# A change to a kernel

A Trainium2 kernel in raw Bass. Each change is traced through the code before it is run; then its result is given, and at the end why.

## The inputs

From the reference program:

~~~python
D_MODEL = 1024
BATCH = 1
SEQ = 2048
DEPTH = 1
DEC_BATCH = 8
DEC_SEQ = 8
PAST_LEN = 16384
PAGE_SIZE = 128
N_MEM = 256
MIX_WIDTH = 2 * D_MODEL
ML_WIDTH = D_MODEL
ML_HEADS = 4
ML_HEAD_DIM = ML_WIDTH // ML_HEADS
CONV_CH = D_MODEL // 2
CONV_K = 3
XA_WIDTH = D_MODEL // 2
XA_HEADS = 4
XA_HEAD_DIM = XA_WIDTH // XA_HEADS
CHUNK = 64
EPS = 1e-6
IN_SIZES = [ML_WIDTH] * 5 + [ML_HEADS, ML_HEADS] + [CONV_CH] * 4 + [XA_WIDTH] * 2
IN_COLS = sum(IN_SIZES)
kernel_name = "hybrid_mlstm_shortconv_memxattn_step"
_drawn_inputs = setup_inputs
def setup_inputs(seed: int = 0) -> dict:
    key = jax.random.key(seed)
    ks = jax.random.split(key, 20)
    nrm = jax.random.normal
    f32 = jnp.float32
    x_prompt = nrm(ks[0], (BATCH, SEQ, D_MODEL), f32)
    x_sample = nrm(ks[1], (DEC_BATCH, DEC_SEQ, D_MODEL), f32)
    state_mlstm_C = 0.05 * nrm(ks[2], (DEPTH, DEC_BATCH, ML_HEADS, ML_HEAD_DIM, ML_HEAD_DIM), f32)
    state_mlstm_n = 0.5 * nrm(ks[3], (DEPTH, DEC_BATCH, ML_HEADS, ML_HEAD_DIM), f32)
    state_mlstm_m = jax.random.uniform(ks[4], (DEPTH, DEC_BATCH, ML_HEADS), f32, 0.0, 4.0)
    state_conv = 0.5 * nrm(ks[5], (DEPTH, DEC_BATCH, CONV_K - 1, CONV_CH), f32)
    cache_mem_k = nrm(ks[6], (DEPTH, DEC_BATCH, N_MEM, XA_HEADS, XA_HEAD_DIM), f32)
    cache_mem_v = nrm(ks[7], (DEPTH, DEC_BATCH, N_MEM, XA_HEADS, XA_HEAD_DIM), f32)
    mem_prompt = nrm(ks[8], (BATCH, N_MEM, D_MODEL), f32)
    g_norm = 1.0 + 0.05 * nrm(ks[9], (DEPTH, D_MODEL), f32)
    w_in = nrm(ks[10], (DEPTH, D_MODEL, IN_COLS), f32) * D_MODEL ** -0.5
    forget_bias = jnp.tile(jnp.linspace(3.0, 6.0, ML_HEADS, dtype=f32), (DEPTH, 1))
    b_if = jnp.concatenate([0.1 * nrm(ks[11], (DEPTH, ML_HEADS), f32),
                            forget_bias + 0.1 * nrm(ks[12], (DEPTH, ML_HEADS), f32)], axis=-1)
    g_head = 1.0 + 0.05 * nrm(ks[13], (DEPTH, ML_WIDTH), f32)
    conv_w = nrm(ks[14], (DEPTH, CONV_K, CONV_CH), f32) * CONV_K ** -0.5
    conv_b = 0.02 * nrm(ks[15], (DEPTH, CONV_CH), f32)
    g_mem = 1.0 + 0.05 * nrm(ks[16], (DEPTH, D_MODEL), f32)
    w_mem_kv = nrm(ks[17], (DEPTH, D_MODEL, 2 * XA_WIDTH), f32) * D_MODEL ** -0.5
    w_out = nrm(ks[18], (DEPTH, MIX_WIDTH, D_MODEL), f32) * MIX_WIDTH ** -0.5
    g_final = 1.0 + 0.05 * nrm(ks[19], (D_MODEL,), f32)
    return {"x_prompt": x_prompt, "x_sample": x_sample,
            "state_mlstm_C": state_mlstm_C, "state_mlstm_n": state_mlstm_n,
            "state_mlstm_m": state_mlstm_m, "state_conv": state_conv,
            "cache_mem_k": cache_mem_k, "cache_mem_v": cache_mem_v,
            "mem_prompt": mem_prompt,
            "g_norm": g_norm, "w_in": w_in, "b_if": b_if, "g_head": g_head,
            "conv_w": conv_w, "conv_b": conv_b, "g_mem": g_mem, "w_mem_kv": w_mem_kv,
            "w_out": w_out, "g_final": g_final}
def setup_inputs(seed=0):
    import zlib
    import numpy as np
    out = dict(_drawn_inputs(seed))
    spreads = {}
    factors = {'g_head': 2.912, 'conv_b': 8.0, 'cache_mem_k': 3.737, 'cache_mem_v': 2.917}
    for name, (base, spread) in spreads.items():
        noise = np.random.default_rng([zlib.crc32(name.encode()), seed]).standard_normal(out[name].shape)
        drawn = base * np.exp(spread * noise) if base else spread * noise
        out[name] = __import__('jax').numpy.asarray(drawn.astype(out[name].dtype))
    for name, factor in factors.items():
        out[name] = (out[name] * factor).astype(out[name].dtype)
    return out
~~~

## The kernel

This version passes the check below. Parts that the changes do not touch are left out, as marked.

~~~python
from contextlib import ExitStack
import concourse.bass as bass
from concourse import mybir
F32 = mybir.dt.float32
F32R = mybir.dt.float32r
ALU = mybir.AluOpType
ACT = mybir.ActivationFunctionType
AX = mybir.AxisListType
P = 128
D = 1024
KD = D // P
T = 2048
DB, DT = 8, 8
TS = DB * DT
TT = T + TS
NT = T // P
H = 4
HD = 256
XD = 128
CC = 512
NM = 256
EPS = 1e-6
MASKED = -1e30
XA_SCALE = XD ** -0.5
K_SCALE = HD ** -0.5
COL_QK, COL_TM, COL_IF, COL_CV = 0, 2048, 5120, 5128
COL_XA = COL_CV + 4 * CC
KM = 8
SQ = 32
WORK_PARTS = [(0, 1024), (1024, 1536), (1536, 2048)]
class Semaphores:
    def __init__(self, nc, stage):
        self.nc, self.made, self.stage = nc, {}, stage
    def __getitem__(self, name):
        if name not in self.made:
            self.made[name] = self.nc.alloc_semaphore(f"{name}_{self.stage}")
        return self.made[name]
def wait(eng, sem, value):
    if isinstance(value, int) and value <= 0:
        return
    eng.wait_ge(sem, value)
def layer(nc, x_prompt, x_sample, st_C, st_n, st_m, st_conv, mem_k, mem_v, mem_prompt,
          g_norm, w_in, b_if, g_head, conv_w, conv_b, g_mem, w_mem_kv, w_out, g_final,
          y_prompt, y_sample, C_prompt, n_prompt, m_prompt, conv_prompt, mk_prompt, mv_prompt,
          C_sample, n_sample, m_sample, conv_sample):
    ctx = ExitStack()
    with ctx:
        S, X, M = (Semaphores(nc, stage) for stage in ("proj", "attend", "recur"))
        ctx.enter_context(nc.allow_non_contiguous_dma(reason="small states and gates change their layout"))
        def dram(name, shape):
            return nc.dram_tensor(name, shape, F32, kind="Internal").ap()
        def sb(c, name, shape, dt=F32, side="left"):
            return c.enter_context(nc.sbuf_tensor(name, shape, dt, side=side))
        w = dict(
            qk=dram("scr_qk", (16, P, TT)), xa=dram("scr_xa", (8, P, TT)), vo=dram("scr_vo", (16, P, TS)), vob=dram("scr_vob", (3, T // SQ, SQ, SQ, SQ)), z=dram("scr_z", (8, P, TT)),
            yc=dram("scr_yc", (4, P, TT)), acc=dram("scr_acc", (TT + TS, D)),
            gate=dram("scr_gate", (16, TT)), negr=dram("scr_negr", (H, TT)),
            a=dram("scr_a", (H, TT)), g=dram("scr_g", (H, TT)), ws=dram("scr_ws", (H, TT)),
            em=dram("scr_em", (H, TT)), last=dram("scr_last", (2, H * NT)), mprev=dram("scr_mprev", (H * NT,)),
            mkT=dram("scr_mkT", (P, H, NM)),
            wc=dram("scr_wc", (H * NT + H * DB,)))
        bank = [ctx.enter_context(nc.psum_tensor(f"bank{i}", [P, 512], F32)) for i in range(8)]
        ident = sb(ctx, "ident", [P, P])
        columns = gate_columns(lambda *a: sb(ctx, *a))
        def overlay(at, name, shape, dt=F32):
            with ExitStack() as c:
                if at:
                    sb(c, "to_" + name, [P, at // 4])
                return sb(c, name, shape, dt)
        last_y = overlay(0, "last_y", [P, 2, KM, P], F32R)
        raw = sb(ctx, "raw", [P, KD, 512])
        work = sb(ctx, "work", [P, 2112])
        xf = overlay(0, "xf", [P, 7, 4, HALF])
        wide = overlay(0, "m_wide", [P, 8 * D])
        syhl = overlay(4 * D, "m_s_y", [P, 8, 2, TS], F32R)
        convw = sb(ctx, "convw", [P, 2, 4, D], F32R)
        columns["sg"] = overlay(153600, "sg", [P, 3, 2, H])
        yh, yl = (overlay(137216 + 4 * D * i, name, [P, KM, P], F32R) for i, name in enumerate(("out_yh", "out_yl")))
        block = ctx.enter_context(nc.Block())
        with ExitStack() as c01:
            wstage = sb(c01, "wstage", [P, D])
            spare = sb(c01, "spare", [P, 640])
            xh = sb(c01, "xh", [P, 7, 4, HALF], F32R)
            with ExitStack() as c:
                sb(c, "xl_front", [P, 28 * HALF - (SLOTS + 2) * D])
                rows = sb(c, "rows", [P, SLOTS, D])
                gm, junk = sb(c, "gm", [P, D]), sb(c, "junk", [P, D])
            xl = sb(c01, "xl", [P, 7, 4, HALF], F32R)
            with ExitStack() as c:
                project(nc, block, S, X, lambda *a: sb(c, *a), bank, ident, w, xf, convw, wstage, xh, xl, rows, gm, junk, raw, work, yh, yl,
                        columns, x_prompt, x_sample, g_norm, mem_prompt, g_mem, w_mem_kv, mk_prompt, mv_prompt, w_in, w_out, b_if,
                        g_head, conv_w, conv_b, st_conv, st_m, conv_prompt, conv_sample, m_prompt, m_sample)
        area = sb(ctx, "area", [P, AREA])
        nT = sb(ctx, "nT", [P, 2, DB * H])
        mask, smask = sb(ctx, "mask", [P, P]), sb(ctx, "smask", [P, 4 * DT])
        sb(ctx, "shift", [P, 24])
        kv = overlay(0, "s_kv", [P, 16, D])
        wmh, wml = sb(ctx, "wm_h", [P, KM, D], F32R), sb(ctx, "wm_l", [P, KM, D], F32R)
        late_w = tuple(overlay(4 * 4 * D * i, name, [P, 4, D], F32R) for i, name in enumerate(("x_wx_h", "x_wx_l")))
        res = overlay(46080, "x_res", [P, 2, D])
        attend(nc, block, S, X, overlay, bank, w, ident, raw, work, convw, area, nT, mask, smask, kv, late_w, res, yh, yl, wmh, wml,
               work[:, 2104:2112], mem_k, mem_v, mv_prompt, w_out, x_prompt, x_sample, st_n)
        recur(nc, block, X, M, overlay, bank, w, ident, raw, last_y, work, wide, syhl, area, nT, mask, smask, columns, late_w, res, yh, yl,
              wmh, wml, g_final, st_C, C_prompt, n_prompt, C_sample, n_sample, y_prompt, y_sample)
def gate_columns(sb):
    return dict(gc=sb("gc", [P, H, NT]), wsc=sb("wsc", [P, H, NT]), emc=sb("emc", [P, H, NT]), wcb=sb("wcb", [P, H * NT]))
def qk_tiles(raw):
    return raw.ap().rearrange("p k n -> p (k n)").rearrange("p (s f t) -> p s f t", s=2, f=16)
def late_weights(raw):
    return raw.ap().rearrange("p (k a) n -> p k (a n)", a=2)
def tile_rows(ap, t):
    return ap[t * P:(t + 1) * P, :]
def row_bcast(v, n):
    return v.partition_broadcast(n)
HALF = 352
PASS = 2 * HALF
PASSES = TT // PASS
ROW_TILES = [[(PASS * s + max(0, P * i - 64 * (s == 1)), 64 if i == (5, 0, 5)[s] else P) for i in range(6)]
             for s in range(PASSES)]
PRODUCTS = ("A11 B11", "S1 T1", "S2 T2", "A12 B21", "S3 T3", "S4 B22", "A22 T4")
A11, S1, S2, A12, S3, S4, A22 = range(7)
HOME = {(0, 0): A11, (0, 1): A12, (1, 0): S3, (1, 1): A22}
def pieces(s, tile):
    a, n = ROW_TILES[s][tile]
    at = a - PASS * s
    out = []
    for half in range(2):
        lo, hi = max(at, HALF * half), min(at + n, HALF * (half + 1))
        if lo < hi:
            out.append((half, lo - HALF * half, hi - lo, lo - at))
    return out
def x_rows(x_prompt, x_sample, s, tile):
    a, n = ROW_TILES[s][tile]
    return x_prompt[0, a:a + n, :] if a < T else x_sample.rearrange("b t d -> (b t) d")
NR = 8
SLOTS = 7
WARM = 30
ORDER = [("v", 0), ("gate", 0), ("v", 1), ("u", 0), ("qk", 0), ("cv", 0), ("qk", 1), ("u", 1), ("qk", 2), ("cv", 1),
         ("qk", 3), ("u", 2), ("qk", 4), ("cv", 2), ("qk", 5), ("u", 3), ("qk", 6), ("cv", 3), ("qk", 7), ("z", 0),
         ("v", 2), ("z", 1), ("v", 3), ("z", 2), ("o", 0), ("z", 3), ("o", 1), ("zx", 0), ("o", 2), ("zx", 1),
         ("o", 3), ("qx", 0), ("qx", 1)]
PAIRS = [job for job in ORDER if job[0] != "gate"]
UNITS_A_PASS = len(ORDER)
JOBS = [(s, kind, i) for s in range(PASSES) for kind, i in ORDER]
FIRST_COLUMN = {"qk": COL_QK, "v": COL_TM, "o": COL_TM + D, "z": COL_TM + 2 * D, "qx": COL_XA, "zx": COL_XA + 512}
LOADS, SQUARES, NORMS, BACKS, SUMS = 3, 4, 5, 6, 27
EVERY = 4
def raw_pairs(raw):
    return raw.ap().rearrange("p k n -> p (k n)").rearrange("p (r k n) -> p r k n", r=2, k=KD)
def pair_weights(w_in, kind, i):
    rows = w_in[0].rearrange("(k p) n -> p k n", p=P)
    if kind in ("u", "cv"):
        first, second = {"u": (1, 2), "cv": (0, 3)}[kind]
        return [(slice(P * j, P * (j + 1)), rows[:, :, COL_CV + a * CC + P * i:COL_CV + a * CC + P * (i + 1)])
                for j, a in enumerate((first, second))]
    at = FIRST_COLUMN[kind] + 2 * P * i
    return [(slice(0, 2 * P), rows[:, :, at:at + 2 * P])]
class Chain:
    def __init__(self, eng, sem, base=0):
        self.eng, self.sem, self.base, self.n = eng, sem, base, 0
    def step(self, instruction):
        instruction.then_inc(self.sem, 1)
        self.n += 1
    def sync(self):
        wait(self.eng, self.sem, self.base + self.n)
class Counts:
    def __init__(self):
        blocks = pairs = convs = 0
        last = [0] * 7
        loads, stores = [0, 0], [[0, 0], [0, 0]]
        posts = [0, 0]
        self.block, self.pair, self.free, self.loaded, self.stored, self.posted, self.convs = [], [], [], [], [], [], []
        for s, kind, i in JOBS:
            n = 0 if kind == "gate" else 7
            self.convs.append(convs)
            convs += kind == "u"
            self.block.append(blocks)
            self.free.append(list(last))
            for b in range(n):
                last[b] = blocks + b + 1
            blocks += n
            p = pairs % 2
            self.pair.append(pairs)
            if kind == "gate":
                self.loaded.append(None)
                self.stored.append(None)
                self.posted.append(tuple(posts))
                continue
            loads[p] += 16 * len(pair_weights_count(kind))
            self.loaded.append(loads[p])
            self.stored.append([list(x) for x in stores][p])
            for n in stored_rows(kind):
                stores[p][n] += 16 * store_parts(s, kind, i)
            self.posted.append(tuple(posts))
            if kind in ("z", "zx"):
                posts[0] += 2
            elif kind in ("u", "cv"):
                posts[0] += 1
            pairs += 1
        self.stores = stores
        self.posts = posts[0]
def pair_weights_count(kind):
    return (0, 1) if kind in ("u", "cv") else (0,)
def store_parts(s, kind, i):
    if kind == "qk":
        return 1 if i < 4 else 5
    return (4 + (s == PASSES - 1)) if kind in ("v", "o") else 1
def stored_rows(kind):
    return {"u": (), "cv": (0,), "gate": ()}.get(kind, (0, 1))
COUNTS = Counts()
def project(nc, block, S, X, sb, bank, ident, w, xf, convw, wstage, xh, xl, rows, gmem, junk, raw, work, yh, yl, columns, x_prompt, x_sample,
            g_norm, mem_prompt, g_mem, w_mem_kv, mk_prompt, mv_prompt, w_in, w_out, b_if,
            g_head, conv_w, conv_b, st_conv, st_m, conv_prompt, conv_sample, m_prompt, m_sample):
    wch, wcl = convw[:, 0], convw[:, 1]
    gcol = gmem[:, 0:KD]
    wraw = raw_pairs(raw)
    wt = sb("wt", [P, 3, 4, P])
    wh, wl = sb("wh", [P, 7, 4, P], F32R), sb("wl", [P, 7, 4, P], F32R)
    snap = sb("snap", [P, 4, HALF])
    stage = sb("stage", [P, 2, 2, PASS])
    xin = sb("xin2", [P, D])
    gx = sb("gx2", [P, D])
    wkv = (*(stage[:, 0].rearrange("p a n -> p (a n)")[:, 0:D], stage[:, 1].rearrange("p a n -> p (a n)")[:, 0:D]),
           snap.ap().rearrange("p a n -> p (a n)")[:, 0:D])
    memT = work[:, 0:KD * NM].rearrange("p (k s) -> p k s", k=KD)
    kvs = work[:, 0:2048].rearrange("p (i n) -> p i n", i=4)
    mkT = xin[:, :].rearrange("p (h s) -> p h s", h=H)
    ss1, sd1, rs1 = (sb(n, [P, NR]) for n in ("ss1", "sd1", "rs1"))
    eps = sb("eps", [P, 1])
    ss = sb("ss2", [P, 6, 2])
    ms = sb("ms2", [P, 6])
    rs = sb("rs2", [P, 6])
    mhalf = sb("mhalf", [P, 1])
    gall = sb("gall", [P, 15, 8])
    graw, gd = gall[:, 0:KD], gall[:, KD:12]
    gate_weights = gall.ap().rearrange("p k n -> p (k n)")
    small = sb("small", [P, 88])
    cw = small[:, 8:20].rearrange("p (a j) -> p a j", a=3)
    cb = small[:, 20:24]
    cst = small[:, 24:88].rearrange("p (b w j) -> p b w j", b=DB, w=2)
    keep = sb("keep", [P, 4, 2])
    cnew = sb("cnew", [P, 1 + DB, 2, 4])
    us = sb("us", [P, DB, 10])
    bif = sb("bif", [P, 1])
    R96 = H * NT + H * DB
    gi, gf, gF, gt, gz, gw = (sb(n, [R96, P]) for n in ("gi", "gf", "gF", "gt", "gz", "gw"))
    gi2, gf2 = gF, gw
    gm = sb("gm1", [R96, 1])
    fl, gl, mn, mprev = (sb(n, [H, NT]) for n in ("fl", "gl", "mn", "mprev"))
    ut = work[:, 0:PASS + 2]
    yc = work[:, PASS + 2:2 * PASS + 2]
    th = (work[:, 0:PASS], work[:, PASS + 2:2 * PASS + 2])
    thc = sb("thc", [P, PASS])
    crow = thc[0:72, 0:P]
    srow = gt[0:88, :]
    gst = work[:, 0:HALF]
    N = len(JOBS)
    G = 2 * UNITS_A_PASS + 1
    CN = COUNTS
    LAST_U = JOBS.index((PASSES - 1, "u", 3))
    mkT0, q0, yc0 = (work[:, a:b].rearrange("p (h t) -> p h t", h=4) for a, b in WORK_PARTS)
    pr0 = wstage[:, :].rearrange("p (h t) -> p h t", h=H)
    mx0, nb0, sums0, rsum0 = (work[:, 2048 + H * i:2048 + H * (i + 1)] for i in range(4))
    def row_count(u):
        return P if u < 2 else ROW_TILES[0][u - 2][1]
    def moved(u):
        return sum(1 if x < 2 else len(pieces(0, x - 2)) for x in range(u + 1))
    def backs(u, kh):
        src = bank[2 * (u % 2) + kh].ap().rearrange("p (k n) -> p k n", k=4)
        if u < 2:
            return [(memT[:, 4 * kh:4 * kh + 4, u * P:(u + 1) * P], src)]
        return [(xf[:, HOME[half, kh], :, to:to + n], src[:, :, at:at + n]) for half, to, n, at in pieces(0, u - 2)]
    def place(q):
        return q % UNITS_A_PASS
    def source(q, b):
        r = wraw[:, CN.pair[q] % 2]
        return (r[:, 0:4, 0:P], wt[:, 0], wt[:, 1], r[:, 4:8, 0:P], r[:, 0:4, P:2 * P], r[:, 4:8, P:2 * P], wt[:, 2])[b]
    def next_block(q, i):
        return {0: (2, i - 4), 1: (2, i + 3)}.get(q, (q + 1, i))
    def halves(q, b):
        return wh[:, b], wl[:, b], wl[:, b]
    def made(q, b):
        return 4 * CN.pair[q] + {1: 1, 2: 2, 4: 3, 6: 4}.get(b, 0)
    def blocks(q):
        return 0 if q >= N or JOBS[q][1] == "gate" else 7
    def first_of_pass(q):
        return q < N and q > 0 and place(q) == 0
    def turned_tile(q, after):
        s, at = q // UNITS_A_PASS, place(q) - after
        return at // EVERY if s < PASSES - 1 and at >= 0 and at % EVERY == 0 and at // EVERY < 6 else None
    def dest(q, n):
        s, kind, i = JOBS[q]
        c = slice(PASS * s, PASS * (s + 1))
        to, at = {"qk": (w["qk"], 2 * i), "z": (w["z"], 2 * i),
                  "qx": (w["xa"], 2 * i), "zx": (w["xa"], 4 + 2 * i), "cv": (w["yc"], i)}[kind]
        return to[at + n, :, c]
    def store_squares(sp, q, n, sem):
        s, kind, i = JOBS[q]
        f, made = 2 * (i % 4) + n, stage[:, CN.pair[q] % 2, n, :]
        groups = (min(T, PASS * (s + 1)) - PASS * s) // SQ
        to = w["vob"][("v", "o", "qk").index(kind), PASS // SQ * s:PASS // SQ * s + groups]
# ... lines 302 to 317 left out
    def _(sp):
# ... lines 319 to 396 left out
        def gate_chain(q):
# ... lines 398 to 438 left out
            if at == 23:
                sp.wait_ge(S["wc_stored"], 16)
                sp.dma_start(columns["wcb"][:, :], row_bcast(w["wc"][0:H * NT], P)).then_inc(S["decay_loaded"], 16)
# ... lines 442 to 481 left out
            sp.wait_ge(S["conv_state_stored"], 2 * 16)
            sp.wait_ge(S["decay_loaded"], 16)
            sp.wait_ge(S["gate_stored"], 16 * gate_stores[0])
        finish()
    @block.gpsimd
    def _(pool):
        pool.memset(eps[:, :], EPS).then_inc(S["eps_ready"], 1)
        pool.memset(ident[:, :], 0.0).then_inc(S["ident_zero"], 1)
        pool.wait_ge(S["ident_zero"], 1)
        pool.affine_select(out=ident[:, :], in_=ident[:, :], compare_op=ALU.not_equal, fill=1.0, base=0,
                           pattern=[[-1, P]], channel_multiplier=1).then_inc(S["ident_ready"], 1)
        pool.memset(mhalf[:, :], -0.5).then_inc(S["pool_set"], 1)
        pool.memset(ss[:, :, :], 1.0).then_inc(S["pool_set"], 1)
        def combine(q):
            if q >= N or JOBS[q][1] == "gate":
                return
            r = CN.pair[q]
            old = CN.block[[x for x in range(q) if JOBS[x][1] != "gate"][-1]] if r else 0
            pool.wait_ge(S[f"raw_loaded{r % 2}"], CN.loaded[q])
            x = wraw[:, r % 2]
            b11, b12, b21, b22 = x[:, 0:4, 0:P], x[:, 0:4, P:2 * P], x[:, 4:8, 0:P], x[:, 4:8, P:2 * P]
            wait(pool, S["w_low"], old + 2 if r else 0)
            pool.tensor_tensor(wt[:, 0], b12, b11, ALU.subtract).then_inc(S["t_ready"], 1)
            pool.wait_ge(S["t_ready"], 4 * r + 1)
            wait(pool, S["w_low"], old + 3 if r else 0)
            pool.tensor_tensor(wt[:, 1], b22, wt[:, 0], ALU.subtract).then_inc(S["t_ready"], 1)
            pool.tensor_tensor(b12, b22, b12, ALU.subtract).then_inc(S["t_ready"], 1)
            pool.wait_ge(S["t_ready"], 4 * r + 2)
            wait(pool, S["w_low"], old + 7 if r else 0)
            pool.tensor_tensor(wt[:, 2], b21, wt[:, 1], ALU.subtract).then_inc(S["t_ready"], 1)
        def add(q):
            if JOBS[q][1] == "gate":
                return
            r = CN.pair[q]
            pool.wait_ge(S["snap"], 4 * r + 4)
            before_write(pool, q, 1)
            pool.tensor_tensor(outputs(q)[1][1], snap[:, 3, :], snap[:, 1, :], ALU.add).then_inc(S["out_pool"], 1)
        steps = [0]
        def rstd(q):
            i = turned_tile(q, SQUARES)
            if i is None:
                return
            s = q // UNITS_A_PASS
            pool.wait_ge(S["x_squared"], 2 * (6 * s + i) + 2)
            def sync(instruction):
                instruction.then_inc(S["pool_step"], 1)
                steps[0] += 1
                pool.wait_ge(S["pool_step"], steps[0])
            if steps[0] == 0:
                pool.wait_ge(S["pool_set"], 2)
            c = slice(i, i + 1)
            sync(pool.tensor_tensor(ms[:, c], ss[:, i, 0:1], ss[:, i, 1:2], ALU.add))
            sync(pool.tensor_scalar(ms[:, c], ms[:, c], 1.0 / D, EPS, ALU.mult, ALU.add))
            pool.tensor_tensor(rs[:, c], ms[:, c], mhalf[:, :], ALU.pow).then_inc(S["x_rstd"], 1)
        def sums(q):
            s, at = q // UNITS_A_PASS, place(q) - SUMS
            if s >= PASSES - 1 or not 0 <= at < 4:
                return
            done = sum(len(pieces(x + 1, i)) for x in range(s + 1) for i in range(6))
            if at == 0:
                pool.wait_ge(S["x_back0"], done)
                pool.wait_ge(S["x_back1"], done)
            else:
                pool.wait_ge(S["s_made"], 4 * s + at)
            out, a, b, op = ((S1, S3, A22, ALU.add), (S2, S1, A11, ALU.subtract), (S3, A11, S3, ALU.subtract),
                             (S4, A12, S2, ALU.subtract))[at]
            pool.tensor_tensor(xf[:, out], xf[:, a], xf[:, b], op).then_inc(S["s_made"], 1)
        combine(0)
        combine(2)
        for q in range(N):
            rstd(q)
            add(q)
            sums(q)
            if q:
                combine(q + 2)
    @block.tensor
    def _(pe):
        def product(q, b, out, first):
            pe.wait_ge(S["w_low"], CN.block[q] + b + 1)
            if place(q) == 0:
                pe.wait_ge(S["x_low"], 7 * (q // UNITS_A_PASS) + b + 1)
            for k in range(4):
                pe.matmul(out, wh[:, b, k, :], xh[:, b, k, :], start=(first and k == 0), stop=False, skip_group_check=True)
                pe.matmul(out, wh[:, b, k, :], xl[:, b, k, :], start=False, stop=False, skip_group_check=True)
                m = pe.matmul(out, wl[:, b, k, :], xh[:, b, k, :], start=False, stop=(k == 3), skip_group_check=True)
            m.then_inc(S["product"], 1)
        def gates(q):
            s = q // UNITS_A_PASS
            wait(pe, S["x_back0"], sum(len(pieces(x, i)) for x in range(1, s + 1) for i in range(6)))
            wait(pe, S["x_back1"], sum(len(pieces(x, i)) for x in range(1, s + 1) for i in range(6)))
            if s == 0:
                pe.wait_ge(S["gd_ready"], 1)
            for k in range(4):
                for j, (at, x) in enumerate(((0, A11), (4, A12), (0, S1), (KD, A22))):
                    m = pe.matmul(bank[6][32 * j:32 * j + 32, 0:HALF], gate_weights[:, 8 * (at + k):8 * (at + k) + 32],
                                  xf[:, x, k, :], start=(k == 0), stop=(k == 3), skip_group_check=True)
            m.then_inc(S["gates_summed"], 1)
        def turn(q):
            i = turned_tile(q, NORMS)
            if i is None:
                return
            s = q // UNITS_A_PASS
            n = ROW_TILES[s + 1][i][1]
            pe.wait_ge(S["x_normed"], 6 * s + i + 1)
            for k in range(KD):
                m = pe.transpose(bank[6 + k // 4][:, (k % 4) * P:(k % 4) * P + n], xin[:n, k * P:(k + 1) * P], ident[:n, :n])
            m.then_inc(S["x_turned2"], 1)
        def turn_columns(q):
            if q != G + 22:
                return
            pe.wait_ge(S["gate_ws_scaled"], 1)
            pe.wait_ge(S["gate_em"], 1)
            pe.wait_ge(S["gate_scanned"], 1)
            pe.wait_ge(S["gate_evacuated"], PASSES)
            for n, tile in enumerate((gi, gw, gt)):
                m = pe.transpose(bank[6][:, n * R96:(n + 1) * R96], tile[:, :], ident[:R96, :R96])
            for j in range(4):
                for n, tile in enumerate((gi, gw, gt)):
                    m = pe.matmul(bank[7][32 * j:32 * j + DT, 8 * n:8 * n + 8], tile[:, 0:DT],
                                  ident[:R96, H * NT:R96].rearrange("p (h i j) -> p j i h", h=H, i=2)[:, j], start=True,
                                  stop=True, skip_group_check=True)
            m.then_inc(S["columns_turned"], 1)
        def turn_small(q):
            if q != 2:
                return
            pe.wait_ge(S["small_loaded"], 64)
            pe.wait_ge(S["gate_evacuated"], 1)
            pe.transpose(bank[7][:, 0:88], srow, ident[:88, :88]).then_inc(S["small_turned"], 1)
        def turn_states(q):
            if q != G + 18:
                return
            pe.wait_ge(S["post"], CN.posted[LAST_U][0] + 1)
            pe.wait_ge(S["gate_evacuated"], PASSES)
            pe.transpose(bank[7][0:72, 0:P], cnew.ap().rearrange("p s w j -> p (s w j)"), ident[:, :]).then_inc(S["states_turned"], 1)
        pe.wait_ge(S["ident_ready"], 1)
        for k in range(WARM):
            pe.transpose(bank[7][:, 0:P], ident[:, :], ident[:, :])
        done = [0]
        def key_values(steps):
            for m in range(done[0], done[0] + steps):
                k, st = m // 2, m % 2
                pe.wait_ge(S[f"wkv_loaded{k % 3}"], 16 * (k // 3 + 1))
                for kv in range(2):
                    last = pe.matmul(bank[4 + 2 * st + kv][:, :], memT[:, k, st * P:(st + 1) * P],
                                     wkv[k % 3][:, kv * 512:(kv + 1) * 512], start=(k == 0), stop=(k == KD - 1))
                if st:
                    last.then_inc(S["wkv_used"], 1)
            done[0] += steps
        for u in range(NR):
            n, p = row_count(u), u % 2
            if u < 2:
                pe.wait_ge(S[f"rows_loaded{u}"], 16)
            else:
                pe.wait_ge(S["rows_normed"], u - 1)
            if u >= 2:
                pe.wait_ge(S["back0"], moved(u - 2))
                pe.wait_ge(S["back1"], moved(u - 2))
            for k in range(KD):
                m = pe.transpose(bank[2 * p + k // 4][:, (k % 4) * P:(k % 4) * P + n],
                                 rows[:n, u % SLOTS, k * P:(k + 1) * P], ident[:n, :n])
            m.then_inc(S["x_turned"], 1)
            if u == 1:
                pe.wait_ge(S["back0"], 2)
                pe.wait_ge(S["back1"], 2)
            if u:
                key_values(2 if u == 1 else 1)
        key_values(2 * KD - NR)
        def first_scores():
# ... lines 650 to 692 left out
    def _(act):
# ... lines 694 to 702 left out
        def x_high(q, b):
            if first_of_pass(q):
# ... lines 705 to 708 left out
                act.activation(xh[:, b], xf[:, b], ACT.Copy).then_inc(S["x_high"], 1)
# ... lines 710 to 756 left out
        def gate_chain(q):
# ... lines 758 to 768 left out
            if at == 24:
                act.wait_ge(S["columns_turned"], 1)
                for n, name in enumerate(("gc", "wsc", "emc")):
                    act.activation(columns[name][:, :, :], bank[6][:, n * R96:n * R96 + H * NT].rearrange("p (h c) -> p h c", h=H),
                                   ACT.Copy).then_inc(S["columns_made"], 1)
                act.wait_ge(S["gate_set"], 7)
                for j in range(4):
                    rows = slice(32 * j, 32 * j + DT)
                    act.activation(columns["sg"][rows], bank[7][rows, 0:24].rearrange("p (n i h) -> p n i h", n=3, i=2),
# ... lines 778 to 829 left out
        def first_high(b):
# ... lines 831 to 835 left out
            act.activation(xh[:, b], xf[:, b], ACT.Copy).then_inc(S["x_high"], 1)
# ... lines 837 to 907 left out
    def _(dve):
# ... lines 909 to 917 left out
        def x_low(q, b):
            if first_of_pass(q):
                s = q // UNITS_A_PASS
                dve.wait_ge(S["x_high"], 7 * s + b + 1)
                dve.tensor_tensor(xl[:, b], xf[:, b], xh[:, b].bitcast(F32), ALU.subtract).then_inc(S["x_low"], 1)
# ... lines 923 to 1087 left out
        dve.memset(columns["sg"][:, 0:2], 0.0).then_inc(S["gate_set"], 1)
        dve.memset(columns["sg"][:, 2:3], 1.0).then_inc(S["gate_set"], 1)
# ... lines 1090 to 1111 left out
        def first_low(b):
            dve.wait_ge(S["x_high"], b + 1)
            dve.tensor_tensor(xl[:, b], xf[:, b], xh[:, b].bitcast(F32), ALU.subtract).then_inc(S["x_low"], 1)
# ... lines 1115 to 1203 left out
def attend(nc, block, before, S, overlay, bank, w, ident, raw, work, convw, area, nT, mask, smask, kv, late_w, res, yh, yl, wmh, wml, gh,
# ... lines 1205 to 1212 left out
    nrow = overlay(32768, "x_nrow", [DB * H, HD])
    wst_other = overlay(33792, "x_wst", [P, D])
# ... lines 1215 to 1323 left out
    def _(pe):
        def scores(n):
# ... lines 1326 to 1339 left out
            for j in range(4):
                b = 4 * t + j
                for h in range(H):
                    m = pe.matmul(bank[SCORE[j // 2]][32 * h:32 * h + DT, (j % 2) * NM:(j % 2 + 1) * NM],
                                  sxa[:, h, b * DT:(b + 1) * DT], KT[:, b, h, :], start=True, stop=True,
                                  skip_group_check=True)
# ... lines 1346 to 1356 left out
        def weigh_values(n):
# ... lines 1358 to 1369 left out
            for j in range(4):
                for s in range(2):
                    for h in range(H):
                        m = pe.matmul(bank[PV][32 * h:32 * h + DT, j * XD:(j + 1) * XD], pT[:, j, s, 32 * h:32 * h + DT],
                                      V[:, 4 * t + j, s, h * XD:(h + 1) * XD], start=(s == 0), stop=(s == 1),
                                      skip_group_check=True)
# ... lines 1376 to 1639 left out
def recur(nc, block, before, S, overlay, bank, w, ident, raw, last_y, work, wide, syhl, area, nT, mask, smask, columns, late_w, res, yh, yl,
# ... lines 1641 to 1647 left out
    gc, wsc, emc, wcb = (columns[x] for x in ("gc", "wsc", "emc", "wcb"))
# ... lines 1649 to 1651 left out
    kw = [a.rearrange("p (h d) -> p h d", h=H) for a in (wide[:, 2048:3072], overlay(22560, "m_kw1", [P, D])[:, :])]
    kb = overlay(18464, "m_kb", [P, D])
    C = wide[:, 3072:5128].rearrange("p (h d e) -> p h d e", h=H, d=2)
    sC = (wide[:, 5128:7184].rearrange("p (b d e) -> p b d e", b=4, d=2), overlay(0, "m_s_C", [P, 4, 2, HE]))
# ... lines 1656 to 1659 left out
    svo_wide, svo_last = wide[:, 7760:8144], overlay(35072, "m_s_vo", [P, P])
# ... lines 1661 to 1666 left out
    so, gf = overlay(8224, "m_s_o", [P, 2, HD]), overlay(10272, "m_gf", [P, D])
    acc = (overlay(46080, "m_acc0", [P, D]), overlay(50176, "m_acc1", [P, D]), overlay(14368, "m_acc2", [P, D]))
    few = overlay(32768, "m_few", [P, 64])
# ... lines 1670 to 1672 left out
    skp = overlay(33024, "m_s_kp", [P, 2, 2, P])
    sv = overlay(35584, "m_s_v", [P, 2, HE])
    sgc, swsc, semc = (columns["sg"][:, n] for n in range(3))
# ... lines 1676 to 1688 left out
        return sum(back_of(x) is not None for x in range(t))
# ... lines 1690 to 1896 left out
    def _(pe):
# ... lines 1898 to 1942 left out
        def update(t, j):
# ... lines 1944 to 1955 left out
            else:
                for d in range(2):
                    m = pe.matmul(out[:, 4 * d:4 * d + 4], skw[:, d, :], ones_of, start=True, stop=True,
                                  skip_group_check=True)
            m.then_inc(S["dC_summed"], 1)
        def unit_update(t, u):
            pe.wait_ge(S["t1_ready"], 4 * t + 4)
            pe.wait_ge(S["den_ready"], t + 1)
            for d in range(2):
                for b in range(4):
                    r = slice(32 * b, 32 * b + 32)
                    m = pe.matmul(bank[1 + b][:, d * HD:(d + 1) * HD], skw[r, d, :], sv[r, u % 2, 0:HD], start=True,
                                  stop=True, skip_group_check=True)
# ... lines 1969 to 2031 left out
        def unit_front(t, u):
# ... lines 2033 to 2038 left out
            for d in range(2):
                m = pe.matmul(bank[SPARE][:, 2 * P:2 * P + SG], skp[:, p, d, :], sq[:, p, d, :], start=(d == 0), stop=(d == 1),
                              skip_group_check=True)
            m.then_inc(S["s_front"], 1)
        def unit_numerator(u):
# ... lines 2044 to 2050 left out
            for d in range(2):
                for j in range(4):
                    pe.matmul(bank[SPARE][32 * j:32 * j + DT, 0:HE], sqs[:, d, DT * j:DT * (j + 1)], sC[p][:, j, d, :],
                              start=(d == 0), stop=False, skip_group_check=True)
            for j in range(4):
                m = pe.matmul(bank[SPARE][32 * j:32 * j + DT, 0:HE], ssw[:, DT * j:DT * (j + 1)], sv[:, p, :],
                              start=False, stop=True, skip_group_check=True)
# ... lines 2058 to 2117 left out
    def _(act):
        def weights(t):
# ... lines 2120 to 2122 left out
            for h in range(H):
                act.activation(nm[:, h, :], nm[:, h, :], ACT.Exp, bias=gc[:, h, t:t + 1]).then_inc(S["w_ready"], 1)
        def keys(t):
            if t >= NT:
                return
            if t >= SQUARES_FROM:
                act.wait_ge(S["keys_turned"], t - SQUARES_FROM + 1)
                for h in range(H):
                    act.activation(kw[t % 2][:, h, :], kw[t % 2][:, h, :], ACT.Copy, scale=wsc[:, h, t:t + 1]).then_inc(S["kw_ready"], 1)
# ... lines 2132 to 2134 left out
            for h in range(H):
                act.wait_ge(S["k_turned"], 2 * t + h // 2 + 1)
                act.activation(kw[t % 2][:, h, :], bank[1 + h // 2][:, (h % 2) * HD:(h % 2 + 1) * HD], ACT.Copy,
                               scale=wsc[:, h, t:t + 1]).then_inc(S["kw_ready"], 1)
# ... lines 2139 to 2244 left out
    def _(dve):
# ... lines 2246 to 2276 left out
        def add(s, halves=(0, 1)):
# ... lines 2278 to 2335 left out
        def first_half(t):
# ... lines 2337 to 2347 left out
            ch.step(dve.tensor_tensor(den[:, :], rden[:, :], emc[:, :, t], ALU.max))
            ch.sync()
            dve.reciprocal(rden[:, :], den[:, :]).then_inc(S["den_ready"], 1)
        def update(t, j):
# ... lines 2352 to 2360 left out
            c, decay = C[:, j // 2, j % 2, :], wcb[:, (j // 2) * NT + t:(j // 2) * NT + t + 1]
# ... lines 2362 to 2502 left out
~~~

## The check

Each version is built for the chip and then run in the instruction-level simulator with its race detector on. The run must end, and the outputs must be finite and agree with the reference within bounds. A version can fail by a data race, a semaphore race, a deadlock, NaN or inf, wrong values, a read of memory that it has not written, or a refusal by the build. The simulator fills memory that was never written with NaN and refuses most reads of bytes that still belong to an earlier tile.

## Change 1, to the kernel above

~~~diff
--- before.py
+++ after.py
@@ -79,7 +79,7 @@
         block = ctx.enter_context(nc.Block())
         with ExitStack() as c01:
             wstage = sb(c01, "wstage", [P, D])
-            spare = sb(c01, "spare", [P, 640])
+            spare = sb(c01, "spare", [P, 608])
             xh = sb(c01, "xh", [P, 7, 4, HALF], F32R)
             with ExitStack() as c:
                 sb(c, "xl_front", [P, 28 * HALF - (SLOTS + 2) * D])
@@ -215,7 +215,9 @@
     gcol = gmem[:, 0:KD]
     wraw = raw_pairs(raw)
     wt = sb("wt", [P, 3, 4, P])
+    sb("half_line", [P, 16])
     wh, wl = sb("wh", [P, 7, 4, P], F32R), sb("wl", [P, 7, 4, P], F32R)
+    sb("other_half", [P, 16])
     snap = sb("snap", [P, 4, HALF])
     stage = sb("stage", [P, 2, 2, PASS])
     xin = sb("xin2", [P, D])
~~~

### Trace

1. Hunk 1 cuts `spare` from 640 to 608 floats: 2560 to 2432 bytes per partition. Hunk 2 adds `half_line` (64 bytes) between `wt` and `wh`. Hunk 3 adds `other_half` (64 bytes) between `wl` and `snap`. No semaphore, bank, index or instruction changes; only addresses do.

2. Offsets are counted from the end of `convw`.
   - Before: `wstage` 0, `spare` 4096, `xh` 6656, `xl` 46080, `wt` 85504, `wh` 91648, `wl` 105984, `snap` 120320, `stage` 125952, `xin` 137216.
   - After: `xh` 6528, `xl` 45952, `wt` 85376, `wh` 91584, `wl` 105920. The end of `wl` is 120256, and 64 more puts `snap` at 120320.
   
   The net growth is zero, so `xin` stays at 137216, where `yh` is overlaid. Space closes: the project stack ends where it ended before.

3. Are the padding tensors read by anything? `half_line` and `other_half` are never named again. Closed. Multiples of 64 bytes keep every fp32 start aligned to its element size, which is what the Trainium skill's SBUF page asks. Alignment closes.

4. Do `rows`, `gm` and `junk` still fit in the place of `xl`? `xl_front` is 9856 - 9216 = 640 floats, `rows` is 7168 and `gm` with `junk` is 2048: 9856 floats in all, 39424 bytes, exactly `xl`. They move down with it by 128 bytes. Closed.

5. Does anything rely on the size of `spare`? `xf = overlay(0, "xf", [P, 7, 4, HALF])` is taken before `convw`, so both start at the same address. Its size is 7 * 4 * 352 * 4 = 39424 bytes. `convw` is 2 * 4 * 1024 * 4 = 32768. The overhang is 6656 bytes, exactly `wstage` 4096 plus `spare` 2560. `spare` was the reserved tail of `xf`.

6. After the change `wstage` plus `spare` is 6528 bytes, while `xf` still ends at 6656. The last 128 bytes of `xf` are `xf[:, 6, 3, 320:352]`, in block A22. The first 128 bytes of `xh` are `xh[:, 0, 0, 0:32]`, in block A11. These are now the same bytes.

7. First pass: token tile 5 is (640, 64). `pieces(0, 5)` gives half 1, start 640 - 352 = 288, length 64, so columns 288 to 351 of `HOME[1, 1] = A22` are written by the back copy with `kh` = 1. The shared columns do hold live data. ACT then runs `act.activation(xh[:, b], xf[:, b], ACT.Copy)` with b = 0 and writes the shared bytes. The waits of `first_high` are left out, so its order against that back copy and against the making of S1 cannot be settled.

8. Values in the first pass: `first_low(6)` reads `xf[:, 6]`, and `gates` reads `xf[:, A22, 3, :]` after `x_low` has passed. If the back copy came first, they see A11 numbers in 32 columns of A22. If it came last, `xh[:, 0]` is damaged. Either order spoils finite values.

9. Steady state: is refilling `xf` ordered against reads of `xh`? `turned_tile(q, BACKS)` gives tile 5 at place 6 + 20 = 26. For the next pass tile 5 is (1280, 128), at offset 576, so half 1 columns 224 to 351 are refilled, including 320 to 351. Meanwhile `product(q, 0, ...)` in every job of the current pass reads `xh[:, 0, 0, :]` on PE, from place 0 to place 32 (bar the gate job).

10. Printed waits: `product` waits on `w_low`, and on `x_low` only when `place(q) == 0`. It has no wait on `x_back1`. In the other direction, the back copy needs PE's `x_turned2`, given at place 25, which orders only products issued before it. Products of places around 26 read `xh[:, 0]` while the copy writes it. The indirect order through `w_low` is possible if the copy and the weight split share an engine in the right order; those lines are left out. Formerly no order was needed, because `xf` and `xh` were disjoint.

11. Other readers: Pool's `sums` at place 27 reads A22 for S1 after `x_back0` and `x_back1`. The next ACT write of `xh[:, 0]` comes at the next pass start. That order is not the first concern. Pass 0 products after the refill also multiply by the next pass's A22 rows, another wrong value.

12. Later-stage overlays start from stacks of unchanged size, but `xl`, `wt`, `wh` and `wl` moved by 64 or 128 bytes; `AREA` is not printed, so these moves stay open.

13. Weighing: the 128-byte overlap of `xf` and `xh` is certain. It brings unordered accesses to the same SBUF bytes, ACT or DVE refill against PE reads and probably the first high copy against A22 users, and wrong values on any schedule. The race detector would meet the unordered pair during the run, before outputs are compared. The forecast is a data race.

Verdict before the run: it fails with a data race (chance of passing: 3 in 100).

### Result

The version failed with a data race.

~~~text
RaceCondition: Single-core race (core 0)
READ(xf) without proper synchronization with prior op WRITE(xh) which is Activation instruction #26, but this READ is only synchronized with Activation instructions through #25.
Prior Instruction I-12280 : ACT Activation wait:S[back1_proj]>=9 out=[dt.float32r@xh_set:[[9856, 128], [1, 1408]]] in=[dt.float32@xf_set:[[9856, 128], [1, 1408]], 0, 1, 0] func=ActivationFunctionType.Copy  update:S[x_high_proj]++1
Current Instruction I-16042 : DVE TensorTensor wait:S[back1_proj]>=9 out=[dt.float32@xf_set+1408:[[9856, 128], [1, 1408]]] in=[dt.float32@xf_set+5632:[[9856, 128], [1, 1408]], dt.float32@xf_set+8448:[[9856, 128], [1, 1408]]] op=AluOpType.add  update:S[s_ready_proj]++1
~~~

## Trying a fix

Steps 5 and 6 found it. The DVE sum reads `xf` blocks 4 and 6 (`+5632`, `+8448`), S3 and A22, and ACT instruction #26 writes 1408 floats from the start of `xh`; A22's last 32 floats are those bytes. The repair here is to make `wstage` plus `spare`, 6528 bytes, cover `xf` again without moving `snap` or `xin` against `yh`.

~~~diff
--- before.py
+++ after.py
@@ -72,4 +72,5 @@
         work = sb(ctx, "work", [P, 2112])
         xf = overlay(0, "xf", [P, 7, 4, HALF])
+        sb(ctx, "xf_head", [P, 32])
         wide = overlay(0, "m_wide", [P, 8 * D])
         syhl = overlay(4 * D, "m_s_y", [P, 8, 2, TS], F32R)
~~~

`xf` starts 128 bytes before `convw`, so its overhang past `convw` is 39424 - 128 - 32768 = 6528 bytes, exactly `wstage` plus `spare`. `wide` and `syhl` still lie on `convw`, and both half-line pads stay. The new risk is space: the printed sizes put the end of `sg` at 212960 bytes, against about 208 KiB or 212992, so any other small allocation could exceed it. The 64 and 128 byte moves of step 12 also remain open. Chance of passing: 62 in 100.

The patched version was refused by the build.

~~~text
AssertionError: ran out of SBUF while allocating tensor to_sg (dt.float32[128, 38400]); need 153600B, have 153568B (base=75776, top=229344)
  line 2503, in kernel: layer(nc, *args)
  line 78, in layer: columns["sg"] = overlay(153600, "sg", [P, 3, 2, H])
  line 68, in overlay: sb(c, "to_" + name, [P, at // 4])
  line 53, in sb: return c.enter_context(nc.sbuf_tensor(name, shape, dt, side=side))
~~~

### A second try, on top of the first

The run confirms the cause but shows that the first patch fell short: the build stopped before the simulator, so no race was tested. `sg` needs 153600 + 96 = 153696 bytes above its base and only 153568 remain, 128 too few. Before `xf_head` it fitted exactly, so nothing before the end of `convw` may grow. `spare` must be 640 again, since its cut caused the overlap. With both pads the project tensors from 6656 to `xin` then exceed 137216 by 128, and `yh` is overlaid there. Only the project stack's tail has room: with 32-byte rounding it ended at 153376, below 153600. So `snap`, 5632 bytes, goes behind `gx`. Its old place takes `other_half`'s excess and 5504 bytes of later tensors: five gate tiles 2560, `fl` and `gl` 128, `thc` 2816. `stage`, `xin` and `gx` keep their addresses.

~~~diff
--- before.py
+++ after.py
@@ -72,5 +72,4 @@
         work = sb(ctx, "work", [P, 2112])
         xf = overlay(0, "xf", [P, 7, 4, HALF])
-        sb(ctx, "xf_head", [P, 32])
         wide = overlay(0, "m_wide", [P, 8 * D])
         syhl = overlay(4 * D, "m_s_y", [P, 8, 2, TS], F32R)
@@ -81,5 +80,5 @@
         with ExitStack() as c01:
             wstage = sb(c01, "wstage", [P, D])
-            spare = sb(c01, "spare", [P, 608])
+            spare = sb(c01, "spare", [P, 640])
             xh = sb(c01, "xh", [P, 7, 4, HALF], F32R)
             with ExitStack() as c:
@@ -220,8 +219,12 @@
     wh, wl = sb("wh", [P, 7, 4, P], F32R), sb("wl", [P, 7, 4, P], F32R)
     sb("other_half", [P, 16])
-    snap = sb("snap", [P, 4, HALF])
+    R96 = H * NT + H * DB
+    gi, gf, gF, gt, gz = (sb(n, [R96, P]) for n in ("gi", "gf", "gF", "gt", "gz"))
+    fl, gl = (sb(n, [H, NT]) for n in ("fl", "gl"))
+    thc = sb("thc", [P, PASS])
     stage = sb("stage", [P, 2, 2, PASS])
     xin = sb("xin2", [P, D])
     gx = sb("gx2", [P, D])
+    snap = sb("snap", [P, 4, HALF])
     wkv = (*(stage[:, 0].rearrange("p a n -> p (a n)")[:, 0:D], stage[:, 1].rearrange("p a n -> p (a n)")[:, 0:D]),
            snap.ap().rearrange("p a n -> p (a n)")[:, 0:D])
@@ -246,13 +249,11 @@
     us = sb("us", [P, DB, 10])
     bif = sb("bif", [P, 1])
-    R96 = H * NT + H * DB
-    gi, gf, gF, gt, gz, gw = (sb(n, [R96, P]) for n in ("gi", "gf", "gF", "gt", "gz", "gw"))
+    gw = sb("gw", [R96, P])
     gi2, gf2 = gF, gw
     gm = sb("gm1", [R96, 1])
-    fl, gl, mn, mprev = (sb(n, [H, NT]) for n in ("fl", "gl", "mn", "mprev"))
+    mn, mprev = (sb(n, [H, NT]) for n in ("mn", "mprev"))
     ut = work[:, 0:PASS + 2]
     yc = work[:, PASS + 2:2 * PASS + 2]
     th = (work[:, 0:PASS], work[:, PASS + 2:2 * PASS + 2])
-    thc = sb("thc", [P, PASS])
     crow = thc[0:72, 0:P]
     srow = gt[0:88, :]
~~~

`spare` covers the tail of `xf` again, so the reported overlap is gone. `wh` starts at 91712, half a line off, `snap`'s replacements fill 120448 to 125952 exactly, and the project stack should end at 153504, below `sg`. The new risk is that `snap` now lies where `x_res` comes later and lives until the last job, and `wh` and `wl` sit 64 bytes later than in the passing version; waits left out must cover both against the attend stage. Chance of passing: 62 in 100.

The patched version passed the check.

The run confirms that the stack fits and that no race remains where `snap` now precedes `x_res`; the patched version was not run on a chip. It cures the overlap and keeps both pads, giving up only the cut of `spare`. The second try says the old place of `snap` takes "`other_half`'s excess"; the 128 bytes are both pads', 64 each. Its 32-byte rounding is an assumption, its orders against the attend stage rested on left-out waits, and that `snap` lies where `x_res` comes later rests on `AREA`, which is not printed. It also says that the refused build confirms the cause; that build stopped before the simulator and confirmed nothing about the overlap, which the run of the second patch does. The first try's limit of 212992 bytes was too high: counted as it counts, the message puts the end of the room at 212832.

## Why change 1 failed

The rule is that an overlay has to end before the next buffer that is live with it. `xf` is taken at the start of `convw`, so its tail lies on whatever follows `convw`. The kernel's own arithmetic gives the bound, and `spare` at 640 floats met it exactly; the message shows that nothing orders the first high copy against the DVE add once they share bytes. The build run showed a second limit: the fixed offset of `sg` leaves no byte to add before the end of `convw`.

A chip would be harmed: the Trainium skill's overview calls unsynced concurrent access a real hazard. Even if S1 were right, `first_low(6)` and `gates` would later read A11 numbers inside A22 (not run).

The trace in hindsight. Steps 5 and 6 decided it. Step 1 miscounts the hunks: the diff has two, and both pads are in the second, which changes nothing in the argument. Step 7 left the order of the first high copy open because the waits of `first_high` are not printed; the message settles that this copy is unordered with the DVE add for S1. Step 13 put the refill against PE reads beside "probably the first high copy against A22 users"; the second is the reported pair. The refill race of steps 9 and 10 rested on left-out lines and was not reached. Step 12's doubt is closed by the last run only for the patched version's offsets: `xl` and `wt` back in place, `wh` and `wl` 64 bytes later than in the first kernel, and `snap` behind `gx`.

To carry over. When a filler buffer is shrunk and the bytes are given back further on, compute the end of every overlay that starts before it and compare that with the new start of the next live buffer; an unchanged total does not show that the overlay still fits.
